# A change to a kernel

A Trainium2 kernel in raw Bass. Each change is traced through the code before it is run; then its result is given, and at the end why.

## The inputs

From the reference program:

~~~python
D_MODEL = 2048
BATCH = 1
SEQ = 256
DEPTH = 1
CHUNK = 64
N_MIXERS = 4
CONV_KERNEL = 31
LN_EPS = 1e-5
RWKV_HEAD_DIM = 64
RWKV_HEADS = D_MODEL // RWKV_HEAD_DIM
DECAY_LORA = 96
AAA_LORA = 96
GATE_LORA = 256
GN_EPS = 64e-5
SHORT_KERNEL = 3
FOX_HEAD_DIM = 128
FOX_HEADS = D_MODEL // FOX_HEAD_DIM
Q_BLOCK = 128
D_FF = 4 * D_MODEL
RMS_EPS = 1e-6
D_MIX = D_MODEL
D_POOL = D_MIX // 2
POOL_WINDOWS = (2, 4, 8, 16)
N_POOL_GROUPS = len(POOL_WINDOWS)
POOL_GROUP = D_POOL // N_POOL_GROUPS
D_ATTN = D_MIX - D_POOL
N_HEADS = 8
HEAD_DIM = D_ATTN // N_HEADS
IDX_HEADS = 16
IDX_DIM = 64
INDEXER_SCALE = (IDX_HEADS * IDX_DIM) ** -0.5
MAX_TOPK = 256
N_BUCKETS = 32
MAX_DISTANCE = 128
PEER_HEADS = 8
PEER_KEYS = 128
N_EXPERTS = PEER_KEYS * PEER_KEYS
PEER_QDIM = 256
PEER_HALF = PEER_QDIM // 2
PEER_TOPK = 16
PEER_CHUNK = 128
ALPHA = (2 * DEPTH) ** 0.25
BETA = (8 * DEPTH) ** -0.25
NEG_INF = -1e30
D_IN = sum(SPLIT_SIZES)
_drawn_inputs = setup_inputs
def setup_inputs(seed=0):
    out = dict(first_inputs(seed))
    for name, value in second_inputs(seed + 1).items():
        if name != "x":
            out[name + "_2"] = value
    return out
def setup_inputs(seed=0):
    import zlib
    import numpy as np
    out = dict(_drawn_inputs(seed))
    spreads = {}
    factors = {'norm1_g': 3.041,
     'cc_b_in': 3.117,
     'cc_ln_g': 2.944,
     'cc_ln_b': 3.298,
     'ln2_b_2': 2.79,
     'norm2_g': 3.358,
     'cc_dw_b': 3.354,
     'cc_b_out': 3.996}
    for name, (base, spread) in spreads.items():
        noise = np.random.default_rng([zlib.crc32(name.encode()), seed]).standard_normal(out[name].shape)
        drawn = base * np.exp(spread * noise) if base else spread * noise
        out[name] = __import__('jax').numpy.asarray(drawn.astype(out[name].dtype))
    for name, factor in factors.items():
        out[name] = (out[name] * factor).astype(out[name].dtype)
    return out
~~~

## The kernel

This version passes the check below. Parts that the changes do not touch are left out, as marked.

~~~python
from contextlib import ExitStack
import concourse.bass as bass
from concourse import mybir
F32 = mybir.dt.float32
F32R = mybir.dt.float32r
U32 = mybir.dt.uint32
ACT = mybir.ActivationFunctionType
ALU = mybir.AluOpType
AX = mybir.AxisListType.X
P = 128
TOK = 256
NT = TOK // P
D = 2048
KT = D // P
# ... lines 15 to 35 left out
RING = 8
DENSE = 1472
CUTS = (0, 512, 1024, DENSE)
PIECES = len(CUTS) - 1
EARLY = CUTS[2]
REST = D - DENSE
V_SLOTS = 4
G_IN, G_OUT, G_MLP, G_PROJ, G_MIX, G_QRY, G_END = 0, 8, 12, 44, 54, 58, 62
SUBS = 8
PARTS = 4
# ... lines 46 to 55 stand in the diff
CHUNKS = ((0, 2), (2, 4), (4, 8), (8, 12), (12, 16))
C_ID, C_ONE, C_IOTA, C_CAUSAL, C_CNT, C_HOT, C_ALPHA, C_END = 0, 128, 256, 384, 896, 1920, 2304, 2432
V_N1, V_N2, V_FIN, V_BV, V_BG, V_DWB, V_LNG, V_LNB, V_BOUT, V_L1G, V_L1B, V_PSC, V_END = (
# ... lines 59 to 61 left out
SCORED = ((0, 0, 0), (1, 0, 0), (0, 0, 1), (1, 0, 1), (0, 1), (1, 1), (0, 2), (1, 2), (0, 3), (1, 3))
def build(nc, a, out):
    with ExitStack() as ctx:
        def sem(name):
            return ctx.enter_context(nc.semaphore(name))
        def at(name, offset, shape, dtype=F32):
            return nc.alloc_sbuf_tensor_at(name, [shape[0], *shape[1:]], dtype, offset=offset)
        KB = 1024
        base = (nc.sbuf_base + 63) // 64 * 64
        o_x, o_t, o_ah, o_al = base, base + 16 * KB, base + 32 * KB, base + 48 * KB
        o_raw, o_hi, o_lo = base + 64 * KB, base + 96 * KB, base + 112 * KB
        o_z = base + 128 * KB
        o_c = o_z + 64 * KB
        X = at("X", o_x, [P, KT, TOK])
        T = at("T", o_t, [P, KT, TOK])
# ... lines 77 to 80 left out
        raw = at("raw", o_raw, [P, 4, 4, 512])
# ... lines 82 to 85 left out
        VT = at("VT", o, [P, V_END]); o += V_END * 4
# ... lines 87 to 115 left out
        wt = at("wt", o_z + 48 * KB, [P, KT, IDX_DIM + IDX_HEADS])
# ... lines 117 to 127 left out
        mix_sum = at("mix_sum", o_z + 56 * KB, [P, TOK])
        L = (at("L0", o_z + 32 * KB, [P, HEADS, P]), at("L1", o_z + 48 * KB, [P, HEADS, TOK]))
        pT = (at("pT0", o_z + 36 * KB, [P, HEADS, P]), at("pT1", o_t, [P, 2 * HEADS, P]))
# ... lines 131 to 137 stand in the diff
        s_wk = at("s_wk", o, [P, 4, KEYS]); o += 2 * KB
        cand = at("cand", o, [P, 2, 256]); o += 2 * KB
        cwork = at("cwork", o, [P, 2, 256]); o += 2 * KB
# ... lines 141 to 159 left out
        ering = at("ering", o, [P, 2, RING], U32); o += 64
# ... lines 161 to 173 left out
        part_eid = at("part_eid", o, [P, HALF], U32); o += 256
        part_gate = at("part_gate", o_z + 16 * KB - 1536, [P, PARTS, PARTS, SHARE])
        part_coef = at("part_coef", o_z + 16 * KB - 512, [P, SLOTS])
# ... lines 177 to 188 stand in the diff
        def last_use(name):
            return TOK // 2 + HALF + max(n for n, used in enumerate(PART_ROWS) if used == name)
        wmat = at("wmat", base, [P, NT * PARTS, KEYS, PART])
# ... lines 192 to 199 left out
        vrows = at("vrows", o_z + 16 * KB, [P, RING, REST])
        assert RING * REST * 4 <= 18 * KB
# ... lines 202 to 204 left out
        gb = (at("gain", base, [P, D]), at("shift2", base + 16 * KB, [P, D]))
        y = at("y", base + 48 * KB, [P, NT, D])
        def psum(name):
            return ctx.enter_context(nc.psum_tensor(name, [P, 512], F32))
        bank = [psum(f"bank{m}") for m in range(4)]
# ... lines 210 to 214 left out
        raw_in = sems(*[f"raw_in{c}" for c in range(4)])
        hi_done, lo_done = sems("hi_done", "lo_done")
        sub_used = sem("sub_used")
        bank_done = sems(*[f"bank_done{m}" for m in range(4)])
        bank_free = sems(*[f"bank_free{m}" for m in range(4)])
        passed = sem("passed")
        consts_in, cst2_in, rows_in = sems("consts_in", "cst2_in", "rows_in")
# ... lines 222 to 225 left out
        rbB_ok, brow_ps, brow_ok, brow_out = sems("rbB_ok", "brow_ps", "brow_ok", "brow_out")
# ... lines 227 to 229 left out
        n_mean, n_meansb, n_cent, n_sq, n_var, n_eps, n_root, n_out, n_hi, n_op = (
# ... lines 231 to 235 left out
        wt_in, wt2_ok, poolw_in, BT_in, tail_ps, tail_ok = sems("wt_in", "wt2_ok", "poolw_in", "BT_in", "tail_ps", "tail_ok")
# ... lines 237 to 241 left out
        subk_in, subT_ps, subT_ok, hn_ps, hn_ok = sems("subk_in", "subT_ps", "subT_ok", "hn_ps", "hn_ok")
        key_ps, key_ok, gcen_ok, gexp_ok, eid_ok = sems(
            "key_ps", "key_ok", "gcen_ok", "gexp_ok", "eid_ok")
        row_in = sems(*[f"row_in{j}" for j in range(RING)])
# ... lines 246 to 249 left out
        zsum_ok = sem("zsum_ok")
        half_ok, half_ps = n_hi["ln1"], n_op["ln1"]
        vhi_ok, vlo_ok, ghi_ok, glo_ok, piece_used, vring_ok = sems(
# ... lines 253 to 258 stand in the diff
            def __call__(self, instruction, hold=True):
                instruction.then_inc(self.semaphore, 1)
                self.count += 1
# ... lines 262 to 268 left out
        w_mx = a["w_out_2"][0].rearrange("(k p) (g n) -> g p k n", p=P, n=512)
        w_v = a["peer_v"][0][:, 0:DENSE].rearrange("(i p) n -> i p n", p=P)
        w_qr = a["peer_wq"][0].rearrange("(k p) (g n) -> g p k n", p=P, n=512)
# ... lines 272 to 277 left out
        def _(sp):
            def conv_chunk(c, g):
                for half in range(2):
                    sp.dma_start(raw[:, c, :, 256 * half:256 * half + 256],
                                 w_conv[bass.ds(g, 1), :, 4 * c:4 * c + 4, half, :]
                                 .rearrange("o p k n -> (o p) k n")).then_inc(raw_in[c], 16)
            def chunk(c, view, g, G):
                sp.wait_ge(lo_done, G * SUBS + (2 * c + 2 - SUBS))
                sp.dma_start(raw[:, c, :, :], view[bass.ds(g, 1), :, 4 * c:4 * c + 4, :]
                             .rearrange("o p k n -> (o p) k n")).then_inc(raw_in[c], 16)
            sp.dma_start(cst[:, 0:C_CAUSAL], a["table"][:, 0:C_CAUSAL]).then_inc(BT_in, 16)
            for c in range(4):
                cols = slice(c * D // 4, (c + 1) * D // 4)
                sp.dma_start(xnat[:, :, cols], a["x"][0].rearrange("(t p) d -> p t d", p=P)[:, :, cols]
# ... lines 292 to 294 left out
            sp.dma_start(cst[:, C_CAUSAL:C_END], a["table"][:, C_CAUSAL:C_END]).then_inc(cst2_in, 16)
            with sp.Fori(1, G_OUT) as g:
                for c in range(4):
                    sp.wait_ge(lo_done, g * SUBS + (2 * c + 2 - SUBS))
                    conv_chunk(c, g)
            with sp.Fori(0, 4) as g:
                for c in range(4):
                    chunk(c, w_co, g, g + G_OUT)
            with sp.Fori(0, 4) as q:
                for part, view in enumerate((w_1, w_2)):
                    with sp.Fori(0, 4) as g:
                        for c in range(4):
                            chunk(c, view[bass.ds(q, 1)].rearrange("o g p k n -> (o g) p k n"), g,
                                  q * 8 + g + (G_MLP + 4 * part))
# ... lines 309 to 327 stand in the diff
            sp.wait_ge(row_used, RING + TOK // 2 + HALF + 3 * SHARE)
            value_rows(0, 0)
            sp.wait_ge(row_used, RING + NT * SLOTS)
            for i in range(1, V_SLOTS):
                value_rows(i, i)
            with sp.Fori(1, KEYS // V_SLOTS) as r:
                for slot in range(V_SLOTS):
                    sp.wait_ge(piece_used, 12 * r + (3 * slot - 3))
                    value_rows(V_SLOTS * r + slot, slot)
            sp.wait_ge(glo_ok, KEYS // 2)
            for i, name in enumerate(("ln2_g", "ln2_b")):
                sp.dma_start(gb[i][:], a[name].broadcast_to([P, D])).then_inc(gb_in, 16)
            for t in range(NT):
                for half in range(2):
                    cols = slice(half * D // 2, (half + 1) * D // 2)
                    sp.wait_ge(y_ok, 2 * t + half + 1)
                    sp.dma_start(out[0, t * P:(t + 1) * P, cols], y[:, t, cols]).then_inc(y_out, 16)
            sp.wait_ge(y_out, 2 * 16 * NT)
        @block.gpsimd
        def _(pool):
            def low_weights(first, end):
                with pool.Fori(first, end) as G:
                    for s in range(SUBS):
                        pool.wait_ge(hi_done, G * SUBS + (s + 1))
# ... lines 352 to 368 left out
            low_weights(G_OUT, G_QRY)
            def gather(table, t, first, n):
                with pool.Fori(0, n // (2 * RING)) as r:
                    for half in range(2):
                        nc.gpsimd.tensor_copy(ering[:, half, :],
                                              eid[:, t, bass.ds((2 * r + half) * RING + first % SLOTS, RING)]
# ... lines 375 to 387 stand in the diff
                for g in range(1, 2 if t else 4):
                    pool.wait_ge(eid_ok, CHOSEN.index((t, g)) + 1)
                    gather(a["peer_u"][0], t, t * SLOTS + g * SLOTS // 4, SLOTS // 4)
            pool.wait_ge(eid_ok, len(CHOSEN) + 1)
            for n, name in enumerate(PART_ROWS):
                N = SLOTS + HALF + n
                half = N // RING % 2
                if n % RING == 0:
                    nc.gpsimd.tensor_copy(ering[:, half, :], part_eid[:, n:n + RING]).then_inc(ering_ok, 1)
                    pool.wait_ge(ering_ok, N // RING + 1)
                if name == "x3":
                    pool.wait_ge(alpha_ps, 1)
                    pool.wait_ge(rest_ok, 1)
                if name == "x4":
                    pool.wait_ge(alpha_ps, 2)
                before = [m for m in range(n) if PART_ROWS[m] == name]
                pool.wait_ge(row_used, RING + max([N - RING] + [SLOTS + HALF + m for m in before]) + 1)
                pool.indirect_dma_start(part_row[name], None, a["peer_u"][0],
                                        bass.IndirectOffsetOnAxis(ering[:, half, n % RING:n % RING + 1], 0)
                                        ).then_inc(row_in[n % RING], 16)
            def value_gathers(Q, half, t):
# ... lines 409 to 412 left out
                for j in range(RING):
                    pool.sem_inc(passed, 1)
                    pool.wait_ge(row_used, N * RING + (j + 1))
# ... lines 416 to 419 left out
            pool.wait_ge(row_used, RING + NT * SLOTS)
# ... lines 421 to 429 left out
        def _(pe):
            def group(hi, lo, G, ready, base, step, order, hooks, both=None):
                for s in range(SUBS):
# ... lines 433 to 435 left out
                    pe.wait_ge(lo_done, G * SUBS + (s + 1))
                    for m in range(4):
                        if s == 0:
                            pe.wait_ge(bank_free[m], G + 1)
                        for k in range(2):
                            wh = w_hi[:, s % 4, k, order[m] * P:(order[m] + 1) * P]
                            wl = w_lo[:, s % 4, k, order[m] * P:(order[m] + 1) * P]
                            dst, kt = bank[m][:, 0:TOK], 2 * s + k
# ... lines 444 to 452 left out
                        if s == SUBS - 1:
                            last.then_inc(bank_done[m], 1)
                    if s < SUBS - 1:
                        last.then_inc(sub_used, 1)
# ... lines 457 to 464 left out
            for m in range(4):
                pe.sem_inc(bank_free[m], 1)
            def turn_vectors():
                pe.wait_ge(consts_in, 16 * 11)
# ... lines 469 to 471 left out
            def turn_taps():
                pe.wait_ge(rows_in, 32)
                pe.wait_ge(n_out["rms1"], KT)
# ... lines 475 to 601 left out
            pe.wait_ge(poolw_in, 16)
# ... lines 603 to 664 left out
            def first_sum():
                pe.wait_ge(sum_ok, SHIFT_TILES)
                nc.tensor.matmul(misc[0][:, 0:TOK], ones, mix_sum[:], start=True, stop=True).then_inc(n_mean["ln1"], 1)
            groups(A_hi, A_lo, G_MIX, 3, mix_op, both=A)
            groups(A_hi, A_lo, G_MIX + 3, 1, mix_op, hooks={2: first_sum}, both=A)
            def rest_sum(m):
                pe.wait_ge(bank_free[m], G_QRY + 1)
                return nc.tensor.matmul(misc[2][:, 0:TOK], ones, X[:, SHIFT_TILES + m, :], start=(m == 0), stop=(m == 3))
            def rest_squares(m):
                pe.wait_ge(n_sq["ln1"], 3 + m + 1)
# ... lines 675 to 679 left out
            for m in range(1, 4):
                last = rest_sum(m)
                if m == 3:
                    last.then_inc(n_mean["ln1"], 1)
                rest_squares(m - 1)
            rest_squares(3).then_inc(n_var["ln1"], 1)
            def subkeys_turned():
                pe.wait_ge(subk_in, 16)
                for i in range(2):
                    last = nc.tensor.transpose(misc[3][:, i * P:(i + 1) * P], subk[:, i, :], ident)
                last.then_inc(subT_ps, 1)
# ... lines 691 to 706 stand in the diff
                pe.wait_ge(bank_free[1], G_QRY + 2)
                pe.wait_ge(subT_ok, 1)
                for t in range(NT):
                    score(misc[t], t, 0, 2)
            def second_head():
                pe.wait_ge(bank_free[3], G_QRY + 2)
                pe.wait_ge(hn_ok, 4)
                for t in range(NT):
                    score(misc[2 + t], t, 2, 2)
# ... lines 716 to 722 stand in the diff
                        score(misc[2 * (g % 2) + t], t, 4 * g, 4)
                return work
            def first_queries(*tiles):
                for m in tiles:
                    pe.wait_ge(bank_free[m], G_QRY + 1)
                for k in range(KT):
                    pe.wait_ge(n_out["ln1"], 2 * (k // 2) + 2)
                    pe.wait_ge(raw_in[k // 4], (G_QRY + 9) * 16)
# ... lines 731 to 758 stand in the diff
            first_queries(2)
            pe.wait_ge(key_ok, SCORED.index((1, 0, 0)) + 1)
# ... lines 761 to 771 stand in the diff
                pe.wait_ge(eid_ok, CHOSEN.index((t, 3)) + 1)
                for k in range(2):
                    last = nc.tensor.transpose(misc[t][:, k * P:(k + 1) * P], eijs[:, t, k, :], ident)
                last.then_inc(keyT_ps, 1)
            acc = ((bank[0], bank[1], misc[0]), (bank[2], bank[3], misc[1]))
# ... lines 777 to 779 left out
            def alpha_tokens(t):
                for c in range(PIECES):
                    last = nc.tensor.matmul(acc[t][c][:, 0:CUTS[c + 1] - CUTS[c]], alpha_id,
                                            hnat[:, t, CUTS[c]:CUTS[c + 1]], start=True, stop=False)
                last.then_inc(alpha_ps, 1)
            def part_tokens(q):
                for c in range(4):
                    pe.wait_ge(hn_ok, 9 + max(4 * q + c - 1, 0))
                    nc.tensor.matmul((bank[2], misc[1])[c % 2][:], pick[:, q, :], hnat[:, 1, 512 * c:512 * c + 512],
                                     start=True, stop=True).then_inc(hn_ps, 1)
            def to_parts(src, at_col, n):
                pe.wait_ge(half_ok, n)
                for q in range(PARTS):
                    last = nc.tensor.matmul(bank[3][:, at_col + q * HALF:at_col + (q + 1) * HALF], pick[:, q, :], src,
# ... lines 794 to 800 left out
            def quads(first, rounds):
                with pe.Fori(first, first + rounds) as r:
                    for h in range(2):
# ... lines 804 to 809 left out
                        for i in range(4):
                            last = nc.tensor.matmul(misc[2 + h][:, i * P:(i + 1) * P], hot[:, h, 1, i, :],
                                                    hot[:, h, 0, i, :], start=True, stop=True)
                        last.then_inc(quad_ps, 1)
            for m in range(4):
                pe.wait_ge(bank_free[m], G_END + 1)
            turn_keys(0)
            part_tokens(0)
            pe.wait_ge(key_neg_ok, 1)
            alpha_tokens(0)
            turn_weights()
# ... lines 821 to 824 left out
            pe.wait_ge(hn_ok, 13)
# ... lines 826 to 828 left out
            for q in range(2):
                part_weights(q)
                part_tokens(2 + q)
                if q:
                    pe.wait_ge(half_ok, 3)
                    pe.wait_ge(hn_ok, 9 + 4 * PARTS)
# ... lines 835 to 844 left out
            def products(u, c, t, stop=False):
                cols = slice(CUTS[c], CUTS[c + 1])
                vh, vl = v_hi[u % 2][:, cols], v_lo[:, u, cols]
                dst = acc[t][c][:, 0:CUTS[c + 1] - CUTS[c]]
# ... lines 849 to 869 left out
        def _(act):
            def round_sub(G, s, raw_count):
                act.wait_ge(raw_in[s // 2], raw_count)
                if s >= 4:
                    act.wait_ge(sub_used, G * 7 + (s - 3))
                elif s == 3:
                    if not (isinstance(G, int) and G == 0):
                        act.wait_ge(bank_done[3], G)
                elif not (isinstance(G, int) and G == 0):
                    act.wait_ge(sub_used, G * 7 + (s - 2))
                nc.scalar.copy(w_hi[:, s % 4], raw[:, s // 2, 2 * (s % 2):2 * (s % 2) + 2, :]).then_inc(hi_done, 1)
# ... lines 881 to 888 left out
            def landed(G):
# ... lines 890 to 902 left out
            def rms_tiles(n, g, base):
                for m in range(4):
                    k = 4 * g + m
                    act.wait_ge(n_out[n], k + 1)
                    nc.scalar.copy(A_hi[:, k, :], T[:, k, :]).then_inc(n_hi[n], 1)
# ... lines 908 to 917 left out
            act.dma_start(rb[:], a["rel_bias"]).then_inc(rows_in, 16)
            act.dma_start(dwn[0:4 * TAPS, :], a["cc_dw"][0].rearrange("j (c n) -> (j c) n", c=4)).then_inc(rows_in, 16)
# ... lines 920 to 942 left out
            def tap_diagonals(g, taps):
                for i in range(2):
                    for j in taps:
                        nc.scalar.activation(diag[:, i, j, :], ident, ACT.Copy,
                                             scale=dwT[:, bass.ds(2 * g + i, 1), j:j + 1].rearrange("p o j -> p (o j)")
# ... lines 948 to 997 left out
            for c, (first, end) in enumerate(CHUNKS):
                act.wait_ge(n_out["lnc"], c + 1)
                for k in range(first, end):
                    nc.scalar.activation(T[:, k, :], Z[:, k, :], ACT.Silu, bias=VT[:, V_LNB + k:V_LNB + k + 1],
                                         scale=VT[:, V_LNG + k:V_LNG + k + 1]).then_inc(silu_ok, 1)
# ... lines 1003 to 1008 left out
            for g in range(4):
                G = G_OUT + g
# ... lines 1011 to 1018 left out
            def mlp_in(q):
                for g in range(4):
                    G = q * 8 + (G_MLP + g)
# ... lines 1022 to 1030 left out
            def mlp_out(q):
                with act.Fori(0, 4) as g:
                    G = q * 8 + g + (G_MLP + 4)
# ... lines 1034 to 1042 left out
            for g in range(4):
                G = G_MLP + 28 + g
# ... lines 1045 to 1048 left out
            def small_weights():
                take_root("rms3")
                act.wait_ge(n_op["rms3"], KT)
                act.wait_ge(n_mean["rms3"], 1)
                act.wait_ge(brow_out, 16)
                w2 = a["w_in_2"][0].rearrange("(k p) n -> p k n", p=P)
                for p in range(4):
                    act.dma_start(wt[:, 4 * p:4 * p + 4, :], w2[:, 4 * p:4 * p + 4, 5120:5200]).then_inc(wt_in, 16)
            def mixer_tables():
                act.dma_start(poolw[:], a["pool_w"][0].rearrange("g (c p) n -> p g c n", p=P)).then_inc(poolw_in, 16)
# ... lines 1059 to 1065 left out
            def tail():
                act.wait_ge(tail_ps, 1)
                nc.scalar.copy(kw[:], misc[0][0:IDX_DIM + IDX_HEADS, 0:TOK]).then_inc(tail_ok, 1)
                round_sub(G_PROJ + 2, 3, landed(G_PROJ + 2))
                act.wait_ge(tail_ps, 2)
                act.wait_ge(n_op["rms3"], KT)
                nc.scalar.copy(kidx[:], misc[2][:, 0:TOK]).then_inc(tail_ok, 1)
# ... lines 1073 to 1087 left out
            def values(i):
                for kb in range(NT):
                    act.wait_ge(v_ps, 2 * i + kb + 1)
                    nc.scalar.copy(vnat[:, kb, 512 * i:512 * i + 512], misc[2 + kb][:]).then_inc(v_ok, 1)
            def turned(b, before):
                for r in range(2 * (b + 1)):
                    act.wait_ge(pT_ps, before + r + 1)
# ... lines 1095 to 1102 left out
            for i in range(10):
                G = G_PROJ + i
# ... lines 1105 to 1108 left out
            act.wait_ge(bank_done[3], G_MIX)
            for p in range(2):
                act.wait_ge(pm_ok, 4 * p + 4)
                nc.scalar.copy(A_hi[:, 4 * p:4 * p + 4, :], proj[:, 4 * p:4 * p + 4, :]).then_inc(pm_hi, 1)
            values(1)
            for n, (b, i) in enumerate(((1, 0), (0, 0), (1, 1), (0, 1))):
                act.wait_ge(att_ps, n + 1)
                nc.scalar.copy(A_hi[:, 8 + 4 * i:12 + 4 * i, b * P:(b + 1) * P],
                               misc[n][:].rearrange("p (i q) -> p i q", i=4)).then_inc(att_hi, 1)
            load_table(ACT.Sqrt, 3)
            with act.Fori(G_MIX, G_QRY - 1) as G:
                ahead(G, landed(G), landed(G + 1))
            act.dma_start(subk[:], a["peer_subkeys"][0].rearrange("i k d -> k i d")).then_inc(subk_in, 16)
            for s in range(3, SUBS):
                round_sub(G_QRY - 1, s, landed(G_QRY - 1))
                if s == 4:
                    first_mean("ln1", misc[0][:, 0:TOK], misc[0][:, TOK:2 * TOK])
                if s > 4:
                    act.wait_ge(n_cent["ln1"], s - 4)
                    squares("ln1", X, 4 * (s - 5), 4 * (s - 4))
            for m in range(4):
                act.wait_ge(bank_free[m], G_QRY + 1)
                squares("ln1", X, SHIFT_TILES + m, SHIFT_TILES + m + 1)
            rest_of_mean("ln1", misc[2][:, 0:TOK], shift)
# ... lines 1133 to 1139 stand in the diff
            def head_scores(h):
                for t in range(NT):
                    act.wait_ge(key_ps, SCORED.index((t, 0, h)) + 1)
                    scores(misc[2 * h + t], t, 2 * h, 2)
            def group_scores(g):
                for t in range(NT):
                    act.wait_ge(key_ps, SCORED.index((t, g)) + 1)
                    scores(misc[2 * (g % 2) + t], t, 4 * g, 4)
            def tokens_out(first):
                for r in range(first, first + 4):
                    act.wait_ge(hn_ps, r + 1)
                    nc.scalar.copy(hnat[:, r // 4, 512 * (r % 4):512 * (r % 4) + 512], misc[r % 4][:]).then_inc(hn_ok, 1)
# ... lines 1152 to 1154 left out
            nc.scalar.copy(subT[:], misc[3][:, 0:2 * P].rearrange("p (i k) -> p i k", i=2)).then_inc(subT_ok, 1)
            head_scores(0)
            query_out(0, 2)
# ... lines 1158 to 1170 stand in the diff
                act.sem_inc(passed, 1)
                for k in range(2):
                    for i in range(4):
# ... lines 1174 to 1177 left out
                nc.scalar.activation(hot[:, h], hot[:, h], ACT.Relu, bias=cst[:, C_IOTA + 1:C_IOTA + 2], scale=-2.0
# ... lines 1179 to 1181 left out
                for i in range(4):
                    nc.scalar.activation(hot[:, h, 0, i, :], hot[:, h, 0, i, :], ACT.Copy,
                                         scale=coefT[:, t, bass.ds(first + i, 1)]).then_inc(oh_ok, 1)
            def weights_out(t, q, r, h):
                act.wait_ge(quad_ps, 2 * r + (h + 8 * q + 32 * t + 3))
                act.sem_inc(passed, 1)
                nc.scalar.copy(wmat[:, t * PARTS + q, :, bass.ds(8 * r + 4 * h, 4)].rearrange("p i n -> p n i"),
                               misc[2 + h][:].rearrange("p (n i) -> p n i", n=4)).then_inc(mat_ok, 1)
            def part_quads(t, q, more):
                with act.Fori(0, 4 if more else 3) as r:
# ... lines 1192 to 1197 left out
            def weigh(t, first, end):
                act.wait_ge(row_used, RING + SLOTS * t + end)
# ... lines 1200 to 1202 left out
            def part_coefT(q):
                act.wait_ge(coefT_ps, 2 + q)
                nc.scalar.copy(coefT[:, 1, q * PART:(q + 1) * PART], misc[2][:, 0:PART]).then_inc(coefT_ok, 1)
            def part_tokens_out(q):
                for c in range(4):
                    act.wait_ge(hn_ps, 8 + 4 * q + c + 1)
                    nc.scalar.copy(hpart[q % 2][:, 512 * c:512 * c + 512], (bank[2], misc[1])[c % 2][:]).then_inc(hn_ok, 1)
            def keys_out(t):
                act.wait_ge(keyT_ps, t + 1)
                nc.scalar.mul(neg_key[:], misc[t][:, 0:2 * P].rearrange("p (s n) -> p s n", s=2), -1.0).then_inc(key_neg_ok, 1)
                if t:
                    nc.scalar.copy(keyT[:], misc[t][:, 0:2 * P].rearrange("p (s n) -> p s n", s=2)).then_inc(keyT_ok, 1)
# ... lines 1215 to 1218 left out
            def value_high(R, u, cols):
# ... lines 1220 to 1222 left out
                nc.scalar.copy(v_hi[u % 2][:, cols], v_raw[:, u, cols]).then_inc(vhi_ok, 1)
# ... lines 1224 to 1227 left out
            act.wait_ge(eid_ok, CHOSEN.index((0, 3)) + 1)
            nc.scalar.copy(pick[:].rearrange("p q (b n) -> p q b n", b=PARTS), ident.rearrange("p (q n) -> p q n", q=PARTS)
                           .unsqueeze(2).broadcast_to([P, PARTS, PARTS, PART])).then_inc(hn_ok, 1)
# ... lines 1231 to 1235 left out
            nc.scalar.copy(coefT[:, 0, :], misc[2][:, 0:P]).then_inc(coefT_ok, 1)
# ... lines 1237 to 1259 left out
            act.wait_ge(row_used, RING + last_use("x2") + 1)
# ... lines 1261 to 1289 left out
        def _(dve):
# ... lines 1291 to 1345 left out
            for c in range(4):
                dve.wait_ge(part_in[c], 16)
                x1 = xnat[:, 1, 512 * c:512 * c + 512]
# ... lines 1349 to 1438 left out
            def mlp_in(q):
                for g in range(4):
                    G = q * 8 + (G_MLP + g)
# ... lines 1442 to 1451 left out
            def mlp_out(q, last=False):
                for g in range(4):
                    G = q * 8 + (G_MLP + 4 + g)
# ... lines 1455 to 1587 left out
            for g in range(3):
                for m in range(4):
                    dve.wait_ge(bank_done[m], g + (G_MIX + 1))
                    xk = X[:, 4 * g + m, :]
                    step(V.scalar_tensor_tensor(xk, xk, ALPHA, bank[m][:, TOK:2 * TOK], ALU.mult, ALU.add))
                    V.tensor_tensor(xk, bank[m][:, 0:TOK], xk, ALU.add).then_inc(bank_free[m], 1)
                for m in range(4):
                    k = 4 * g + m
                    dve.wait_ge(bank_free[m], g + (G_MIX + 2))
# ... lines 1597 to 1600 left out
            dve.wait_ge(n_meansb["ln1"], 1)
            for p in range(3):
                V.tensor_tensor(X[:, 4 * p:4 * p + 4, :], X[:, 4 * p:4 * p + 4, :], over_tiles(minus_mean, 4), ALU.add
                                ).then_inc(n_cent["ln1"], 1)
# ... lines 1605 to 1608 left out
            for k in range(0, SHIFT_TILES, 2):
                dve.wait_ge(n_sq["ln1"], k // 4 + 1)
# ... lines 1611 to 1617 left out
            for m in range(4):
                xk = X[:, SHIFT_TILES + m, :]
                dve.wait_ge(bank_done[m], G_QRY)
                step(V.tensor_tensor(xk, bank[m][:, TOK:2 * TOK], xk, ALU.add))
                V.tensor_tensor(xk, bank[m][:, 0:TOK], xk, ALU.add).then_inc(bank_free[m], 1)
            def mix_scaled(c):
                first, end = CHUNKS[c]
                step(V.tensor_tensor(X[:, first:end, :], X[:, first:end, :], over_tiles(rstd[:], end - first), ALU.mult))
                for k in range(first, end):
                    V.tensor_scalar(X[:, k, :], X[:, k, :], VT[:, V_L1G + k:V_L1G + k + 1],
                                    VT[:, V_L1B + k:V_L1B + k + 1], ALU.mult, ALU.add).then_inc(n_out["ln1"], 1)
# ... lines 1629 to 1639 left out
            def choose(t, g, *head):
                dve.wait_ge(key_ok, SCORED.index((t, g, *head)) + 1)
# ... lines 1642 to 1677 left out
            rounds = SLOTS // RING
            def expert_dots(t, first, n):
                for r in range(first, first + n):
# ... lines 1681 to 1687 stand in the diff
            iota = cst[:, C_IOTA:C_IOTA + KEYS]
            def part_dots(q, first, n):
                dve.wait_ge(hn_ok, 9 + 4 * (q + 1))
                for i in range(q * SHARE + first, q * SHARE + first + n):
                    N = SLOTS + HALF + i
                    dve.wait_ge(row_in[i % RING], 16 * (N // RING) + 16)
                    V.tensor_tensor_reduce(out=part_row[PART_ROWS[i]], in0=part_row[PART_ROWS[i]], in1=hpart[q % 2][:],
                                           scale=1.0, scalar=0.0, op0=ALU.mult, op1=ALU.add,
                                           accum_out=dots[:, 1, HALF + i:HALF + i + 1]).then_inc(row_used, 1)
            def membership():
# ... lines 1698 to 1701 left out
                V.tensor_scalar(rest[:], hnat[:, :, DENSE:D], ALPHA, None, ALU.mult).then_inc(rest_ok, 1)
# ... lines 1703 to 1706 left out
            def of_members(col):
                return V.tensor_tensor(part_gate[:], bank[3][:, col:col + 256].rearrange("p (q b s) -> p q b s", q=PARTS, b=PARTS),
# ... lines 1709 to 1750 left out
            def gathered(R, t, u):
                N = R + NT * rounds
                for j in (2 * u, 2 * u + 1):
                    dve.wait_ge(row_in[j], 16 * N + 16)
                    dve.wait_ge(row_used, N * RING + (RING + j))
                    V.scalar_tensor_tensor(rest[:, t, :], vrows[:, j, :],
                                           coef[:, t, bass.ds((R - t * rounds) * RING + j, 1)],
                                           rest[:, t, :], ALU.mult, ALU.add).then_inc(row_used, 1)
# ... lines 1759 to 1765 stand in the diff
            choose(0, 1)
            expert_dots(0, 2, 2)
            choose(0, 2)
            expert_dots(0, 4, 3)
            choose(0, 3)
            dve.sem_inc(gcen_ok, 1)
            expert_dots(0, 7, 5)
# ... lines 1773 to 1778 stand in the diff
            choose(1, 2)
            expert_dots(1, 2, 2)
            choose(1, 3)
# ... lines 1782 to 1851 left out
            dve.wait_ge(row_used, (NT + 2) * (SLOTS // RING) * RING + RING)
# ... lines 1853 to 1883 left out
def kernel(**inputs):
# ... lines 1885 to 1890 left out
    for name, short in _INS.items():
        arr = _np.ascontiguousarray(inputs[name])
        arrays[f"in_{name}"] = arr
        args[short] = nc.dram_tensor(f"in_{name}", arr.shape, _mybir.dt.from_np(arr.dtype), kind="ExternalInput").ap()
    table = shape_table()
    arrays["in_table"] = table
    args["table"] = nc.dram_tensor("in_table", table.shape, F32, kind="ExternalInput").ap()
# ... lines 1898 to 1901 left out
~~~

## The check

Each version is built for the chip and then run in the instruction-level simulator with its race detector on. The run must end, and the outputs must be finite and agree with the reference within bounds. A version can fail by a data race, a semaphore race, a deadlock, NaN or inf, wrong values, a read of memory that it has not written, or a refusal by the build. The simulator fills memory that was never written with NaN and refuses most reads of bytes that still belong to an earlier tile.

## Change 1, to the kernel above

~~~diff
--- before.py
+++ after.py
@@ -46,10 +46,10 @@
 PART = TOK // 2 // PARTS
 HALF = SLOTS // 2
 SHARE = HALF // PARTS
-PART_ROWS = ("s0 s1 s2 s3 r0 r1 r2 r3 " * 2
-             + "s0 s1 s2 s3 x1 x2 r2 r3 " * 2
-             + "s0 s1 s2 s3 x1 x2 x3 s0 s1 s2 s3 x1 x2 x3 x4 s0 "
-             + "s1 s2 s3 x1 x2 x3 x4 s0 s1 s2 s3 x1 x3 x4 s0 s1").split()
+PART_ROWS = ("r0 r1 r2 r3 s0 s1 s2 s3 " * 2
+             + "x1 x2 r2 r3 s0 s1 s2 s3 " * 2
+             + "x1 x2 x3 s0 s1 s2 s3 x1 x2 x3 x4 s0 s1 s2 s3 x1 "
+             + "x2 x3 x4 s0 s1 s2 s3 x1 x3 x4 s0 s1 s2 s3 x1 x3").split()
 EARLY_STEPS = TOK // 2 // 4 + 2 * PART // 4
 SHIFT_TILES = 12
 TO_MEAN = -KT / SHIFT_TILES
@@ -131,7 +131,14 @@
         poolw = at("poolw", o_t, [P, 4, 2, 256])
         pbuf = at("pbuf", o_t + 8 * KB, [P, 2, 2, 16 + TOK])
         vnat = at("vnat", o_t + 8 * KB, [P, NT, HEADS * P])
-        qh = at("qh", o_z, [P, KT, TOK])
+        qh = at("qh", o_z, [P, KT // 2, TOK])
+        wq1 = at("wq1", o_hi, [P, KT, 512])
+        wq2 = at("wq2", o_ah, [P, KT, 512])
+        wq3 = (at("wq3_0", o_t, [P, 8, 512]), at("wq3_8", o_z + 8 * KB, [P, 4, 512]), at("wq3_12", o_z + 24 * KB, [P, 4, 512]))
+        def query_weight(g, k):
+            if g < 3:
+                return (wq1, wq2)[g - 1][:, k, :]
+            return wq3[0][:, k, :] if k < 8 else wq3[k // 4 - 1][:, k % 4, :]
         hnat = at("hnat", o_z + 16 * KB, [P, NT, D])
         s_sc = (at("s_sc0", o_z + 32 * KB, [P, KT, KEYS]), at("s_sc1", o_z + 40 * KB, [P, KT, KEYS]))
         o = o_z + 48 * KB
@@ -177,12 +184,9 @@
         hpart = (at("hpart0", o_z + 32 * KB, [P, D]), at("hpart1", o_z + 48 * KB, [P, D]))
         assert o <= o_c + C_END * 4 + V_END * 4 + 5 * KB
         rows_split = at("rows_split", o_hi, [P, RING // 2, D])
-        rows_act = at("rows_act", o_ah, [P, RING // 2, D])
         rows_raw = at("rows_raw", o_raw, [P, RING // 2, D])
-        def row(t, j):
-            if j < RING // 2:
-                return rows_split[:, j, :]
-            return (rows_raw if t else rows_act)[:, j - RING // 2, :]
+        def row(j):
+            return (rows_raw if j < RING // 2 else rows_split)[:, j % (RING // 2), :]
         part_row = {**{f"s{j}": rows_split[:, j, :] for j in range(4)}, **{f"r{j}": rows_raw[:, j, :] for j in range(4)},
                     "x1": at("row_x1", o_z + 40 * KB, [P, D])[:], "x2": at("row_x2", o_z + 56 * KB, [P, D])[:],
                     "x3": at("row_x3", o_z + 16 * KB, [P, D])[:], "x4": at("row_x4", o_z + 24 * KB, [P, D])[:]}
@@ -253,6 +257,8 @@
             "vhi_ok", "vlo_ok", "ghi_ok", "glo_ok", "piece_used", "vring_ok")
         alpha_ps, rest_ok, mixed_ok = sems("alpha_ps", "rest_ok", "mixed_ok")
         gb_in, var_ok, rt_ok, y_ok, y_out = sems("gb_in", "var_ok", "rt_ok", "y_ok", "y_out")
+        wq_in = {(1, 0): (consts_in, 16 * 11), (1, 1): (rows_in, 32), (2, 0): (cst2_in, 16), (2, 1): (brow_out, 16),
+                 (3, 0): (poolw_in, 16), (3, 1): (wt_in, 64)}
         class Steps:
             def __init__(self, engine, semaphore):
                 self.engine, self.semaphore, self.count = engine, semaphore, 0
@@ -309,19 +315,23 @@
             for i, g in enumerate(PROJ_ORDER):
                 for c in range(4):
                     chunk(c, w_pr, g, G_PROJ + i)
-            with sp.Fori(0, 4) as g:
+            def query_weights(dst, g, first, n):
+                sp.dma_start(dst, w_qr[g, :, first:first + n, :]).then_inc(wq_in[g, first // 8][0], 16)
+            for g in range(4):
                 for c in range(4):
-                    chunk(c, w_mx, g, g + G_MIX)
+                    chunk(c, w_mx, g, G_MIX + g)
+                if g == 2:
+                    sp.wait_ge(bank_done[3], G_MIX + 1)
+                    for i in range(1, 3):
+                        query_weights(wq3[i][:], 3, 4 + 4 * i, 4)
             for c in range(4):
                 chunk(c, w_qr, 0, G_QRY)
-            for g in range(1, 4):
-                G = G_QRY + g
-                for c in range(4):
-                    if c < 3:
-                        sp.wait_ge(sub_used, (G - 1) * 7 + (2 * c + 2))
-                    else:
-                        sp.wait_ge(bank_done[3], G)
-                    sp.dma_start(raw[:, c, :, :], w_qr[g, :, 4 * c:4 * c + 4, :]).then_inc(raw_in[c], 16)
+            sp.wait_ge(bank_done[3], G_QRY)
+            for g, dst in ((1, wq1), (2, wq2)):
+                for first in (0, 8):
+                    query_weights(dst[:, first:first + 8, :], g, first, 8)
+            sp.wait_ge(n_var["ln1"], 1)
+            query_weights(wq3[0][:], 3, 0, 8)
             def value_rows(i, slot):
                 sp.dma_start(v_raw[:, slot], w_v[bass.ds(i, 1)].rearrange("o p n -> (o p) n")
                              ).then_inc(part_in[slot], 16)
@@ -375,13 +385,16 @@
                                               ).then_inc(ering_ok, 1)
                         pool.wait_ge(ering_ok, 2 * r + (half + 1 + first // RING))
                         for j in range(RING):
+                            if first == 0 and j == RING // 2:
+                                pool.wait_ge(bank_done[3], G_QRY + 2)
                             pool.wait_ge(row_used, (2 * r + half) * RING + (first + j + 1))
                             pool.sem_inc(passed, 1)
-                            pool.indirect_dma_start(row(t, j), None, table,
+                            pool.indirect_dma_start(row(j), None, table,
                                                     bass.IndirectOffsetOnAxis(ering[:, half, j:j + 1], 0)
                                                     ).then_inc(row_in[j], 16)
             for t in range(NT):
-                pool.wait_ge(bank_done[3], G_END if t else G_QRY)
+                if t == 0:
+                    pool.wait_ge(bank_done[3], G_QRY + 1)
                 for h in range(2):
                     pool.wait_ge(eid_ok, CHOSEN.index((t, 0, h)) + 1)
                     gather(a["peer_u"][0], t, t * SLOTS + h * SLOTS // 8, SLOTS // 8)
@@ -691,16 +704,14 @@
             def tokens_turned(first):
                 for r in range(first, first + 4):
                     if r >= 4:
-                        pe.wait_ge(hn_ok, r - 3)
-                    if r >= 6:
-                        pe.wait_ge(key_ok, SCORED.index((r - 6, 0, 1)) + 1)
+                        pe.wait_ge(key_ok, SCORED.index((r % 2, 2 + (r - 4) // 2)) + 1)
                     for i in range(4):
                         t, k = r // 4, 4 * (r % 4) + i
                         last = nc.tensor.transpose(misc[r % 4][:, i * P:(i + 1) * P], X[:, k, t * P:(t + 1) * P], ident)
                     last.then_inc(hn_ps, 1)
             def score(dst, t, first, n):
                 for i in range(first, first + n):
-                    last = nc.tensor.matmul(dst[:, (i - first) * P:(i - first + 1) * P], qh[:, i, t * P:(t + 1) * P],
+                    last = nc.tensor.matmul(dst[:, (i - first) * P:(i - first + 1) * P], qh[:, i % 8, t * P:(t + 1) * P],
                                             subT[:, i % 2, :], start=True, stop=True)
                 last.then_inc(key_ps, 1)
             def first_head():
@@ -716,7 +727,7 @@
             def key_scores(g):
                 def work():
                     pe.wait_ge(bank_free[3], G_QRY + g + 2)
-                    pe.wait_ge(hn_ok, 8)
+                    pe.wait_ge(hn_ok, 4)
                     if g != 2:
                         pe.wait_ge(key_ok, SCORED.index((1, g - 2) if g == 3 else (1, 0, 1)) + 1)
                     for t in range(NT):
@@ -731,28 +742,25 @@
                     for m in tiles:
                         last = nc.tensor.matmul(bank[m][:, 0:TOK], raw[:, k // 4, k % 4, m * P:(m + 1) * P], X[:, k, :],
                                                 start=(k == 0), stop=(k == KT - 1))
-                        if m == 3 and k % 2 and k < KT - 1:
-                            last.then_inc(sub_used, 1)
                         if k == KT - 1:
                             last.then_inc(bank_done[m], 1)
-            def queries(G, hooks):
+            def queries(g, hooks):
                 for s in range(SUBS):
                     if s in hooks:
                         hooks[s]()
-                    pe.wait_ge(n_out["ln1"], 2 * s + 2)
-                    pe.wait_ge(raw_in[s // 2], (G + 9) * 16)
+                    if s % 4 == 0:
+                        landed, before = wq_in[g, s // 4]
+                        pe.wait_ge(landed, before + (32 if g == 3 and s else 16))
                     for m in range(4):
                         if s == 0:
-                            pe.wait_ge(bank_free[m], G + 1)
+                            pe.wait_ge(bank_free[m], G_QRY + g + 1)
                         for k in range(2):
                             kt = 2 * s + k
                             last = nc.tensor.matmul(bank[m][:, 0:TOK],
-                                                    raw[:, s // 2, 2 * (s % 2) + k, m * P:(m + 1) * P],
+                                                    query_weight(g, kt)[:, m * P:(m + 1) * P],
                                                     X[:, kt, :], start=(kt == 0), stop=(kt == KT - 1))
                         if s == SUBS - 1:
                             last.then_inc(bank_done[m], 1)
-                    if s < SUBS - 1:
-                        last.then_inc(sub_used, 1)
             first_queries(0, 1)
             subkeys_turned()
             first_head()
@@ -761,11 +769,11 @@
             tokens_turned(0)
             first_queries(3)
             second_head()
+            queries(1, {})
+            for g in range(2, 4):
+                queries(g, {2: key_scores(g - 1)})
+            key_scores(3)()
             tokens_turned(4)
-            queries(G_QRY + 1, {})
-            for g in range(2, 4):
-                queries(G_QRY + g, {2: key_scores(g - 1)})
-            key_scores(3)()
             pe.sem_inc(quad_ps, 2)
             pe.sem_inc(piece_used, 2 * PIECES)
             def turn_keys(t):
@@ -1133,7 +1141,7 @@
             take_root("ln1")
             def query_out(g, m):
                 act.wait_ge(bank_done[m], G_QRY + g + 1)
-                nc.scalar.copy(qh[:, 4 * g + m, :], bank[m][:, 0:TOK]).then_inc(bank_free[m], 1)
+                nc.scalar.copy(qh[:, 4 * (g % 2) + m, :], bank[m][:, 0:TOK]).then_inc(bank_free[m], 1)
             def scores(src, t, first, n):
                 nc.scalar.copy(s_sc[t][:, first:first + n, :], src[:, 0:n * P].rearrange("p (i k) -> p i k", i=n)
                                ).then_inc(key_ok, 1)
@@ -1158,13 +1166,13 @@
             tokens_out(0)
             query_out(0, 3)
             head_scores(1)
-            tokens_out(4)
             for g in range(1, 4):
                 if g > 1:
                     group_scores(g - 1)
                 for m in range(4):
                     query_out(g, m)
             group_scores(3)
+            tokens_out(4)
             def hot_quad(t, r, h):
                 q, first = 2 * r + (h + 32 * t), 8 * r + 4 * h
                 act.wait_ge(quad_ps, q + 1)
@@ -1681,7 +1689,7 @@
                     N = r + t * rounds
                     for j in range(RING):
                         dve.wait_ge(row_in[j], 16 * N + 16)
-                        V.tensor_tensor_reduce(out=row(t, j), in0=row(t, j), in1=hnat[:, t, :], scale=1.0,
+                        V.tensor_tensor_reduce(out=row(j), in0=row(j), in1=hnat[:, t, :], scale=1.0,
                                                scalar=0.0, op0=ALU.mult, op1=ALU.add,
                                                accum_out=dots[:, t, r * RING + j:r * RING + j + 1]
                                                ).then_inc(row_used, 1)
@@ -1759,7 +1767,7 @@
             choose(0, 0, 0)
             choose(1, 0, 0)
             choose(0, 0, 1)
-            dve.wait_ge(hn_ok, 8)
+            dve.wait_ge(hn_ok, 4)
             expert_dots(0, 0, 1)
             choose(1, 0, 1)
             expert_dots(0, 1, 1)
@@ -1773,6 +1781,7 @@
             choose(1, 1)
             expert_dots(0, 12, 4)
             gates(0)
+            dve.wait_ge(hn_ok, 8)
             expert_dots(1, 0, 1)
             coefficients(0, SLOTS)
             expert_dots(1, 1, 1)
~~~

### Trace

1. Hunks in order.
- PART_ROWS is reordered (64 names).
- qh shrinks to 8 tiles. wq1, wq2, wq3 and query_weight are added.
- row(j) loses t; rows_act goes.
- wq_in maps the query-weight loads onto six old semaphores.
- SP: query weights 1 to 3 go to the new buffers; the `sub_used` waits go.
- Pool: gather waits change.
- PE: tokens_turned waits, score's `i % 8`, and key_scores' hn_ok 4. queries reads the new buffers and tokens_turned(4) moves behind them.
- ACT: query_out uses `g % 2`; tokens_out(4) moves last.
- DVE: row(j), hn_ok 4, and a later hn_ok 8.

2. Map, in KiB from base: X 0-16, T 16-32, ah/al 32-64, raw 64-96, hi/lo 96-128, z 128-192. wq1 (16·512·4 = 32 KiB) fills 96-128 and wq2 fills 32-64. wq3_0 fills 16-32, wq3_8 fills 136-144, and wq3_12 fills 152-160. qh is 128-136, and hnat is 144-160 with t=1 at 152-160. So wq3_12 shares bytes with hnat t=1 only, and qh ends where wq3_8 begins.

3. Does wq1/wq2 land under live data? SP waits `bank_done[3], G_QRY`. The last mixer group G_QRY-1 brings the count to G_QRY. Its matmuls read w_hi, w_lo and A, and the Trainium skill's TensorE page says matmuls start and complete in program order. ACT and Pool writes of these buffers preceded those matmuls through lo_done. Nothing printed refills them, so this closes.

4. wq3_8 and wq3_12 go out at g == 2 behind `bank_done[3], G_MIX + 1`. By then group G_MIX has consumed A_hi and A_lo, which were built from proj and the attention banks. Where proj sits is left out. Can the wait hang? Chunk 3 of G_MIX+2 already waits for rounding of G_MIX+1's last subtile, which needs w slots freed after group G_MIX. It asks for nothing later than the chunk does.

5. wq3_0 in T waits `n_var["ln1"], 1`, which the last rest_squares matmul increments. The squares were read by then. Later ln1 steps printed (`mix_scaled`) work on X. The exact output tile of squares is left out.

6. Semaphore counts. Group 1 waits consts_in 176+16 and rows_in 32+16. Group 2 waits cst2_in 16+16 and brow_out 16+16. Group 3 waits poolw_in 16+16 and wt_in 64+32. For wt_in two DMAs are issued (first = 8 and 12, both `first // 8` = 1), and the wait asks for all 96, so a partial mix of two in-flight DMAs cannot meet it. Old totals: wt_in 4·16 = 64, and rows_in has the two printed DMAs, 32. PE waits consts_in 16·11 far earlier. New increments come after the mixer, so printed old waits have passed. Left-out waits on cst2_in are not visible.

7. queries(1), s=0: consts_in covers kt 0..7; s=4: rows_in covers 8..15. queries(3), s=4: kt=8 gives wq3[1][:, 0], kt=15 gives wq3[2][:, 3]. The removed `n_out["ln1"]` waits: first_queries had already reached 2·7+2 = 16 on the same engine. Removed sub_used increments had the removed SP waits as their readers; ACT's round_sub stops at G_QRY-1. bank_free waits keep the value G_QRY+g+1.

8. qh reuse. query_out(2, m) overwrites tiles 0..3, last read by first_head and second_head. ACT waits `bank_done[m]` at G_QRY+3, and those scores precede queries(2) on PE. query_out(3, m) overwrites 4..7, read by key_scores(1), a hook inside queries(2); bank_done at G_QRY+4 is later. key_scores(2) reads i = 8..11, i%8 = 0..3, after bank_free[3] = G_QRY+4; query_out runs m in order, so all four are present.

9. misc banks. key_scores(1) writes misc[2..3]. The readers are tokens_out(0) (hn_ok 4) and head_scores(1) (key_ok index of (1,0,1)), and both are waited for. key_scores(2) writes misc[0..1], freed by hn_ok 4. key_scores(3) waits (1,1). tokens_turned(4): r=4,5 wait (0,2),(1,2) for misc[0],[1]; r=6,7 wait (0,3),(1,3) for misc[2],[3]. Each matches the last reader.

10. hnat t=1. tokens_out(4) writes over wq3_12 after hn_ps 5, which follows queries(3) on PE. ACT runs group_scores(3) first, in the order PE produces it. DVE reads `hnat[:, 1]` in expert_dots only after the new hn_ok 8. The pick increment to 9 is behind these on ACT. wmat overwrites X only behind quad_ps, raised after tokens_turned(4).

11. Gathers. j=0..3 go to raw after bank_done[3] = G_QRY+1; the m=3 pass is last over raw. j=4..7 go to 96-128 over wq1; at `first == 0 and j == 4` Pool waits G_QRY+2, the end of queries(1). The Fori has 16//16 = 1 trip, and later gathers follow in order. Deadlock? queries(1) needs query_out(0) on ACT and SP's loads, neither of which needs Pool or DVE rows. DVE stalls at j=4 without holding ACT or PE. For t=1, row j keeps its address, and row_used guards the previous use.

12. PART_ROWS. n=0..3 r and 4..7 s agree with row(j) at the ring's turn. Each trip waits for the ring slot and each earlier same-name use. Last uses: r1 at 9 (before part 0 ends at 16), r3 at 27 (before 32), then x2 48, x4 57, s0 58, s3 61, x1 62, x3 63. wmat[4] needs r0, r1 gone and wmat[5] needs r2, r3 gone; share boundaries 16 and 32 hold. last_use recomputes the wait for x2. vrows waits all rows, RING + 256.

13. First uses move earlier: x1 20→16, x2 21→17, x3 38→34, x4 46→42. x3 keeps `alpha_ps, 1` and `rest_ok, 1`, and x4 keeps `alpha_ps, 2`. Could Pool at 42 wait for something behind dot 42? alpha_tokens(1) follows part_tokens(3), whose hpart[1] needs dots below 32, plus half_ok 3. Where DVE raises half_ok 3 and rest_ok relative to its part_dots calls is left out. The x1 bytes (s_sc1) are finished before `eid_ok, len(CHOSEN) + 1`.

14. Weighing. No printed line shows a fault. The riskiest access is the gather into rows_split over wq1, closed by `pool.wait_ge(bank_done[3], G_QRY + 2)`. Next is hnat t=1 over wq3_12, closed by the moved tokens_turned(4). The residual risk is a deadlock from the earlier x3/x4 waits, or an unseen tenant of the new buffers. The forecast is a pass.

Verdict before the run: it passes the check (chance of passing: 76 in 100).

### Result

The version failed with a data race.

~~~text
PsumBankConflict: PSUM bank conflict (core 0): PE WRITE(misc0) and the earlier Activation READ(misc0) both use PSUM bank 4, partitions 0-31, and nothing orders them: the earlier instruction is Activation instruction #1029 and engine PE is only synchronized with Activation instructions through #1028.
Prior Instruction I-9821 : ACT TensorCopy wait:S[hn_ps]>=5 out=[dt.float32@hnat_107_set+2048:[[4096, 128], [1, 512]]] in=[dt.float32@misc0_set:[[512, 128], [1, 512]]]  update:S[hn_ok]++1
Current Instruction I-7269 :  PE Matmult wait:S[eid_ok]>=7 out=[dt.float32@misc0_set:[[512, 128], [1, 128]]] in=[dt.float32@cst_55_set:[[2432, 128], [1, 128]], dt.float32@eijs_128_set:[[512, 128], [1, 128]]] start_tensor_calc=True stop_tensor_calc=True is_transpose=True tile_size=(128, 128) tile_position=(0, 0) 
~~~

## Trying a fix

The message pairs PE's transpose in `turn_keys(0)`, which waits `eid_ok` 7 and writes misc0, with ACT's `tokens_out(4)` copy for r=4, which waits `hn_ps` 5 and reads misc0. PE knows ACT through #1028 only; that copy is #1029. ACT now runs `group_scores(3)` and then `tokens_out(4)`. `eid_ok` follows key scores, so it says nothing of the later copy, and `bank_free` G_END+1 is older still. Previously `key_scores` made PE wait `hn_ok` 8; the change lowered it to 4 and moved `tokens_turned(4)` last, without a new wait. Step 9 checks only the writes up to `tokens_turned(4)`. PE has to see all four copies before it reuses misc. `part_tokens(0)` already waits `hn_ok` 9, covering later writes, so one wait before `turn_keys(0)` suffices; restoring 8 in `key_scores` would deadlock.

~~~diff
--- before.py
+++ after.py
@@ -822,4 +822,5 @@
             for m in range(4):
                 pe.wait_ge(bank_free[m], G_END + 1)
+            pe.wait_ge(hn_ok, 8)
             turn_keys(0)
             part_tokens(0)
~~~

The first four token copies and the last four bring `hn_ok` to 8, so PE reaches misc0 only after r=4 to 7 are read. ACT's ninth increment, for `pick`, follows those eight on ACT and does not race with the wait. ACT needs nothing of `turn_keys(0)` to finish `tokens_out(4)`, so no cycle appears. The remaining risk is a hidden second fault: the earlier x3 and x4 gathers, or a left-out tenant of the query buffers. A pass is more likely than not. Chance of passing: 82 in 100.

The patched version passed the check.

The run confirms that the patched version passes the check; it was not run on a chip. The patch cures the race and keeps the whole change. "PE has to see all four copies" overstates it: `turn_keys(0)` writes `misc[0]` alone, so `hn_ok` 5 covers it. Waiting for 8 only keeps `turn_keys(0)` from overlapping the r=5 to 7 copies, since `part_tokens(0)` behind it waits for 9 anyway. "Without a new wait" is false too: `tokens_turned(4)` gained `key_ok` waits.

## Why change 1 failed

The Trainium skill's PSUM page decides the case: two engines on one bank and quadrant need a semaphore between them. Before the change, PE's `hn_ok, 8` in `key_scores` stood ahead of `turn_keys(0)` and supplied that order. The page reports `PSUM_COLLISION` and wrong reads when accesses overlap. A chip is therefore exposed whenever they do; how often was not run.

The trace in hindsight. Step 9 stopped short. Its pairings hold, but they end at "r=6,7 wait (0,3),(1,3) for misc[2],[3]. Each matches the last reader." The readers of `tokens_turned(4)` itself, moved to the end of ACT's sequence, were never paired with PE's next writer. Step 1 had recorded the drop to `hn_ok` 4 in `key_scores`, yet no step listed what the lost wait for 8 had protected.

The `bank_free` waits before `turn_keys(0)`, the printed `eid_ok` wait and DVE's order of `choose(0, 3)` before `hn_ok, 8` showed the gap.

Step 10's `hnat` orders hold, but they protect SBUF and say nothing of the PSUM bank. Step 8 holds: `first_head` reads tiles 0 and 1, `second_head` reads 2 and 3, and both precede `queries(2)` on PE. Step 6 is wrong that the new increments all come after the mixer: SP issues the two `wt_in` loads at `g == 2` of the mixer loop, as step 4 says. The reported race does not rest on this. Step 14's "No printed line shows a fault" is false, and its choice of riskiest access missed the PSUM reuse. Step 2 is wrong that `wq3_12` shares bytes with `hnat` t=1 only: `row_x4` starts at the same offset, and `vrows` covers those bytes too. The race does not rest on this either.

To carry over. When a PSUM evacuation moves later on its engine, find the next access by another engine to each bank and quadrant it reads, and check that this access is ordered after the evacuation, by a wait that counts the evacuation or work ordered behind it; `bank_free` and score semaphores raised before it no longer imply it.
